# A change to a kernel

A Trainium2 kernel in raw Bass. Each change is traced through the code before it is run; then its result is given, and at the end why.

## The inputs

From the reference program:

~~~python
D_MODEL = 1024
BATCH = 1
SEQ = 256
DEPTH = 2
DEC_BATCH = 1
DEC_SEQ = 1024
PAST_LEN = 512
GRID_W = 64
DN_DK = 128
DN_DV = 128
DN_HEADS = (D_MODEL // 2) // DN_DV
DN_WIDTH = DN_HEADS * DN_DV
DN_CHUNK = 64
CONV_W = 3
SC_GROUPS = 4
SC_WIDTH = D_MODEL // 4
FO_GROUPS = 4
FO_GROUP_W = (D_MODEL // 4) // FO_GROUPS
FO_WIDTH = FO_GROUPS * FO_GROUP_W
D_MIX = DN_WIDTH + SC_WIDTH + FO_WIDTH
IN_SPLITS = (3 * DN_WIDTH, DN_WIDTH, DN_HEADS, DN_HEADS, DN_HEADS, DN_HEADS,
             SC_WIDTH, SC_WIDTH, SC_WIDTH, FO_WIDTH)
D_IN = sum(IN_SPLITS)
N_EXPERTS = 16
EC_CAPACITY = 2
D_EXPERT = 1024
N_MOD = 6
RMS_EPS = 1e-6
POS_BASE = 10000.0
kernel_name = 'hybrid_deltanet_conv_fourier_ec_diffusion_step'
_drawn_inputs = setup_inputs
def setup_inputs(seed: int = 0) -> dict:
    key = jax.random.key(seed)
    ks = jax.random.split(key, 24)
    f32 = jnp.float32
    nrm = lambda k, shape, s: jax.random.normal(k, shape, f32) * s
    dt = jnp.exp(jax.random.uniform(ks[11], (DEPTH, 2, DN_HEADS), f32,
                                    minval=math.log(1e-3), maxval=math.log(1e-1)))
    return {
        'x_prompt': nrm(ks[0], (BATCH, SEQ, D_MODEL), 1.0),
        'x_sample': nrm(ks[1], (DEC_BATCH, DEC_SEQ, D_MODEL), 1.0),
        'state_delta': nrm(ks[2], (DEC_BATCH, DEPTH, 2, DN_HEADS, DN_DK, DN_DV), DN_DK ** -0.5),
        'c': nrm(ks[3], (DEC_BATCH, D_MODEL), 1.0),
        'c_ctx': nrm(ks[4], (D_MODEL,), 1.0),
        'w_ada': nrm(ks[5], (DEPTH, D_MODEL, N_MOD * D_MODEL), 0.5 * D_MODEL ** -0.5),
        'b_ada': nrm(ks[6], (DEPTH, N_MOD * D_MODEL), 0.02),
        'norm1_w': 1.0 + nrm(ks[7], (DEPTH, D_MODEL), 0.02),
        'norm2_w': 1.0 + nrm(ks[8], (DEPTH, D_MODEL), 0.02),
        'w_in': nrm(ks[9], (DEPTH, D_MODEL, D_IN), D_MODEL ** -0.5),
        'dn_conv_w': nrm(ks[10], (DEPTH, CONV_W, 3 * DN_WIDTH), CONV_W ** -0.5),
        'dn_a_log': jnp.log(jax.random.uniform(ks[12], (DEPTH, 2, DN_HEADS), f32, minval=1.0, maxval=16.0)),
        'dn_dt_bias': jnp.log(jnp.expm1(dt)),
        'dn_norm_w': 1.0 + nrm(ks[13], (DEPTH, DN_DV), 0.02),
        'sc_conv_w': nrm(ks[14], (DEPTH, CONV_W, SC_WIDTH), CONV_W ** -0.5),
        'w_out': nrm(ks[15], (DEPTH, D_MIX, D_MODEL), D_MIX ** -0.5),
        'w_router': nrm(ks[16], (DEPTH, D_MODEL, N_EXPERTS), D_MODEL ** -0.5),
        'w_gate': nrm(ks[17], (DEPTH, N_EXPERTS, D_MODEL, D_EXPERT), D_MODEL ** -0.5),
        'w_up': nrm(ks[18], (DEPTH, N_EXPERTS, D_MODEL, D_EXPERT), D_MODEL ** -0.5),
        'w_down': nrm(ks[19], (DEPTH, N_EXPERTS, D_EXPERT, D_MODEL), D_EXPERT ** -0.5),
        'final_norm_w': 1.0 + nrm(ks[20], (D_MODEL,), 0.02),
    }
def setup_inputs(seed=0):
    import zlib
    import numpy as np
    out = dict(_drawn_inputs(seed))
    spreads = {}
    factors = {'state_delta': 5.7, 'norm2_w': 6.567, 'dn_norm_w': 8.0, 'final_norm_w': 2.945}
    for name, (base, spread) in spreads.items():
        noise = np.random.default_rng([zlib.crc32(name.encode()), seed]).standard_normal(out[name].shape)
        drawn = base * np.exp(spread * noise) if base else spread * noise
        out[name] = jnp.asarray(drawn.astype(out[name].dtype))
    for name, factor in factors.items():
        out[name] = (out[name] * factor).astype(out[name].dtype)
    return out
~~~

## The kernel

This version passes the check below. Parts that the changes do not touch are left out, as marked.

~~~python
from contextlib import ExitStack
import concourse.bass as bass
from concourse import mybir
F32 = mybir.dt.float32
BF16 = mybir.dt.bfloat16
U32 = mybir.dt.uint32
I32 = mybir.dt.int32
ALU = mybir.AluOpType
ACT = mybir.ActivationFunctionType
AX = mybir.AxisListType
ds = bass.ds
P = 128
D = 1024
KT = D // P
DEPTH = 2
LAT, CTX = 1024, 256
LT, CT = LAT // P, CTX // P
T = LT + CT
N = T * P
HEADS = 4
DNW = HEADS * P
SCW = FOW = 256
SC0 = 3 * DNW + DNW + 4 * HEADS
EXPERTS = 16
CAPL, CAPC = 2 * LAT // EXPERTS, 2 * CTX // EXPERTS
CAP = CAPL + CAPC
LEVELS = [1, 2, 4, 8, 16, 32, 64]
EPS = 1e-6
BANK = 512
R_ADA, R_N1, R_N2, R_DNC, R_SCC, R_DNN = 0, 48, 56, 64, 100, 106
ROWS = 107
SH1, SC1, G1, SH2, SC2, G2 = 0, 8, 16, 24, 32, 40
# ... lines 33 to 37 left out
def trunk(nc, x_prompt, x_sample, state_delta, c, c_ctx, w_ada, b_ada, norm1_w, norm2_w, w_in, dn_conv_w,
          dn_a_log, dn_dt_bias, dn_norm_w, sc_conv_w, w_out, w_router, w_gate, w_up, w_down, final_norm_w,
          consts, dft_lat, dft_ctx, pos_row, pos_col, y_prompt, y_sample, new_state):
    xres = nc.dram_tensor("xres", (N, D), F32, kind="Internal").ap()
    xnorm = nc.dram_tensor("xnorm", (N, D), F32, kind="Internal").ap()
    with ExitStack() as ctx:
        def sb(name, shape, dt=F32):
            return ctx.enter_context(nc.sbuf_tensor(name, shape, dt))
        def sem(name):
            return ctx.enter_context(nc.semaphore(name))
        ring = sb("ring", [P, 6 * 4096])
        hT = ring[:, 0:KT * N].rearrange("p (k n) -> p k n", k=KT)
        yT = ring[:, KT * N:2 * KT * N]
        hw = ring[:, 2 * KT * N:].rearrange("p (j k c) -> p j k c", j=4, k=KT)
        area = sb("area", [P, 19200])
        kq = area[:, 0:2560].rearrange("p (c j n) -> p c j n", j=2, n=P)
        ktok = area[:, 2560:3840].rearrange("p (c n) -> p c n", n=P)
        vtok = area[:, 3840:5120].rearrange("p (c n) -> p c n", n=P)
        zT = area[:, 5120:6400]
# ... lines 57 to 59 left out
        spare = [area[:, at:at + N] for at in range(6400, 19200, N)]
# ... lines 61 to 63 left out
        ident, ones, triF, triB = (cst[:, P * i:P * i + P] for i in range(4))
# ... lines 65 to 68 left out
        eps_col = cst[:, P * 22:P * 22 + 1]
        qscale_col = cst[:, P * 22 + 1:P * 22 + 2]
# ... lines 71 to 85 stand in the diff
        small = sb("small", [P, 64])
        tw = sb("tw", [P, 2, 17])
        ix = sb("ix", [P, 2, 17], U32)
        cur = sb("cur", [P, 2, 2])
        curi = sb("curi", [P, 2, 2], U32)
# ... lines 91 to 98 stand in the diff
        ti = area[0:EXPERTS, 17312:17312 + CAP].bitcast(U32)
        tf = area[0:EXPERTS, 17472:17472 + CAP]
        xeL = [area[:, 1024 * i:1024 * i + 1024] for i in range(2)]
# ... lines 102 to 104 left out
        yeT = area[:, 7936:9216].rearrange("p (k n) -> p k n", k=KT)
        yeL = [area[:, 9216 + 1024 * i:10240 + 1024 * i] for i in range(2)]
        yeC = [area[0:CAPC, 11264 + 1024 * i:12288 + 1024 * i] for i in range(2)]
# ... lines 108 to 113 stand in the diff
            return col.unsqueeze(len(col.shape)).to_broadcast(list(col.shape) + [n])
        def over(mat, n):
            return mat.unsqueeze(1).to_broadcast([P, n, P])
        local = []
        def lsem(name):
            s = sem(name)
            local.append(s)
            return s
        loaded = [lsem(f"loaded{i}") for i in range(8)]
        stored = lsem("stored")
        act_step, dve_step, pool_step = lsem("act_step"), lsem("dve_step"), lsem("pool_step")
        mm_a, mm_b, mm_c, mm_d, mm_e = (lsem(f"mm_{x}") for x in "abcde")
# ... lines 126 to 145 stand in the diff
        scattered = [sem("scattered_lat"), sem("scattered_ctx")]
        SCAN, PREV, SEEN, last_of, visited, n = [], {}, {}, {}, {}, 0
# ... lines 148 to 192 left out
        xres_t = xres.rearrange("(t p) d -> t p d", p=P)
        xnorm_t = xnorm.rearrange("(t p) d -> t p d", p=P)
        xs_t = x_sample[0].rearrange("(t p) d -> t p d", p=P)
# ... lines 196 to 204 left out
        def _(sp):
            def load_ring(slot, e):
                w = (wg, wu, wg, wu, wd, wd)[slot]
                half = (0, 0, 1, 1, 0, 1)[slot]
                src = w[ds(e, 1), :, 512 * half:512 * half + 512].rearrange("a (k p) f -> p (a k) f", p=P)
                sp.dma_start(ring[:, 4096 * slot:4096 * slot + 4096].rearrange("p (k f) -> p k f", k=KT),
                             src).then_inc(ring_landed[slot], 16)
# ... lines 212 to 294 stand in the diff
                            sp.wait_ge(mm_a, 8)
                        sp.dma_start(table(i, half), dft_lat[i, :, 512 * half:512 * half + 512].rearrange(
                            "(k p) c -> p k c", p=P)).then_inc(loaded[0], 16)
# ... lines 298 to 318 left out
                for s in (2, 3, 4):
                    load_ring(s, l * EXPERTS)
# ... lines 321 to 330 stand in the diff
            sp.dma_start(g1b[:, 0, :], final_norm_w.rearrange("(a d) -> a d", a=1).to_broadcast([P, D])
                         ).then_inc(loaded[0], 16)
            for t in range(T + 1):
# ... lines 334 to 338 left out
                if t >= 1:
                    sp.wait_ge(dv_b, t)
                    dst = ys_t[t - 1] if t - 1 < LT else yp_t[t - 1 - LT]
# ... lines 342 to 345 left out
        def _(pe):
            mm = nc.tensor.matmul
# ... lines 348 to 377 stand in the diff
                    for k in range(KT):
                        at = (2 + 2 * (t % 2)) * BANK + P * k
# ... lines 380 to 387 left out
                pe.wait_ge(dv_a, 1)
                mm(ps[:, BANK:BANK + 4 * T], triF, gs[:, Q_G, 0:4, :], start=True, stop=True)
# ... lines 390 to 419 stand in the diff
                    for cc in range(T):
                        last = transposes(chunks(PAB[0])[:, cc], kq[:, cc, 0])
# ... lines 422 to 454 left out
                    for i, s in enumerate(LEVELS[1:]):
# ... lines 456 to 465 left out
                        if i < 5:
                            for d in range(2):
                                pe.wait_ge(dv_e, 2 + 2 * i + d + 1)
# ... lines 469 to 474 stand in the diff
                    for step, live in SCAN:
                        for n, x, cc in live:
# ... lines 477 to 487 left out
                        for n, x, cc in live:
                            pe.wait_ge(vnew_sb, 2 * n + 2)
# ... lines 490 to 503 stand in the diff
                            pe.wait_ge(ac_a, 1)
                        if n == 3:
# ... lines 506 to 512 left out
                        if n == 7:
                            pe.wait_ge(dv_a, 3)
# ... lines 515 to 521 stand in the diff
                    for g, (a, b) in enumerate(GROUPS):
                        n = 3 * t + g
                        if n >= 2:
                            pe.wait_ge(ac_b, n - 1)
                        dst = ps[:, 2 * BANK * (n % 2):2 * BANK * (n % 2) + 2 * BANK]
                        for cc in range(a, b):
# ... lines 528 to 533 stand in the diff
                for t in range(2):
                    Y = YF(t)
                    for half in range(3):
                        lo, hi = SPANS[half]
                        dst = ps[:, (4 + n % 2) * BANK:(4 + n % 2) * BANK + hi - lo]
# ... lines 539 to 588 left out
                def gather_T(b):
                    E = epoch[b]
# ... lines 591 to 598 left out
                def slot(i):
                    return ring[:, 4096 * i:4096 * i + 4096].rearrange("p (k f) -> p k f", k=KT)
                def arrived(i):
# ... lines 602 to 608 stand in the diff
                        for m in range(KT):
                            half = m // 4
# ... lines 611 to 615 left out
                            for i in range(2):
                                at = (4 + m % 2) * BANK + CAP * i
# ... lines 618 to 635 left out
                        for m in range(KT):
# ... lines 637 to 641 left out
                            at = (6 + m % 2) * BANK
# ... lines 643 to 646 left out
                            if m % 4 == 3:
                                pe.wait_ge(E["dn_ps"], m + 1)
                                pe.sem_inc(ring_free[4 + half], 1)
# ... lines 650 to 656 stand in the diff
                meet(pe, "pe")
        @block.scalar
        def _(act):
# ... lines 660 to 671 stand in the diff
                        if t >= 1:
                            act.wait_ge(ac_a, t)
# ... lines 674 to 677 left out
                    if t >= 1:
                        u, s = t - 1, int(t - 1 >= LT)
                        act.wait_ge(mm_d, u + 1)
                        for k in range(4):
                            at = (2 + 2 * (u % 2)) * BANK + P * k
# ... lines 683 to 697 left out
                f(gs[:, Q_GL], ps[:, 2 * BANK:2 * BANK + 8 * T].rearrange("p (j t) -> p j t", t=T), ACT.Exp
                  ).then_inc(ac_c, 1)
# ... lines 700 to 723 stand in the diff
                          ).then_inc(rn, 1)
                    act.wait_ge(mm_c, 1)
# ... lines 726 to 740 left out
                    for stp, live in SCAN:
                        for n, x, cc in live:
                            act.wait_ge(vnew_ps, n + 1)
                            if stp:
                                act.wait_ge(upd_ps, PREV[n] + 1)
# ... lines 746 to 751 stand in the diff
                for t in range(2):
                    act.wait_ge(mm_a, 4 * t + 1)
# ... lines 754 to 760 left out
                for n in range(6):
                    t, (a, b) = n // 3, GROUPS[n % 3]
# ... lines 763 to 768 stand in the diff
                    act.wait_ge(po_a, t + 1)
# ... lines 770 to 786 left out
                def modulate(b):
                    E = epoch[b]
# ... lines 789 to 793 left out
                with act.Fori(0, EXPERTS // 2):
                    for b in range(2):
                        E = epoch[b]
# ... lines 797 to 828 left out
        def _(dve):
            v = nc.vector
            step = Steps(dve, dve_step)
# ... lines 832 to 834 left out
            v.memset(tw[:], 0.0)
# ... lines 836 to 861 stand in the diff
                        step(v.tensor_scalar(small[:, 10 + t:11 + t], small[:, t:t + 1], 1.0 / D, EPS, ALU.mult, ALU.add))
                        v.reciprocal(small[:, 10 + t:11 + t], small[:, 10 + t:11 + t]).then_inc(dv_a, 1)
# ... lines 864 to 906 left out
                with dve.Fori(0, HEADS) as h:
# ... lines 908 to 952 left out
                    for i in range(6):
                        for d in range(2):
                            dve.wait_ge(mm_e, 7 + 6 * i + 2 + d + 1)
# ... lines 956 to 961 stand in the diff
                    for stp, live in SCAN:
# ... lines 963 to 983 left out
                    step(v.tensor_scalar(small[:, 10:10 + T], small[:, 0:T], 1.0 / P, EPS, ALU.mult, ALU.add))
                    v.reciprocal(small[:, 10:10 + T], small[:, 10:10 + T]).then_inc(dv_b, 1)
# ... lines 986 to 995 stand in the diff
                    v.tensor_tensor(spare[1], PAB[1], spare[0], ALU.mult).then_inc(dv_a, 1)
                    dve.wait_ge(dv_a, 2 * t + 1)
                    dve.wait_ge(ac_c, t + 1)
                    for tap, (di, si) in ((0, (1, 0)), (4, (0, 1))):
                        for lo, hi in SEGS:
                            ins = v.scalar_tensor_tensor(out=spare[2][:, lo + di:hi - si], in0=spare[1][:, lo + si:hi - di],
# ... lines 1002 to 1064 left out
                def modulate(b):
                    E = epoch[b]
# ... lines 1067 to 1070 left out
                    v.tensor_tensor(xeT[b][:, :, CAPL:CAP], ps[:, 2 * BANK:2 * BANK + CAPC * KT].rearrange(
                        "p (k n) -> p k n", k=KT), spread(A2[:, :, 1], CAPC), ALU.mult).then_inc(E["moe_dve"], 1)
                    dve.wait_ge(E["moe_dve"], 1)
# ... lines 1074 to 1080 stand in the diff
                            dve.wait_ge(E["gate_sb"], m + 1)
                            at = (4 + m % 2) * BANK + CAP
                            v.tensor_tensor(hid[:, m, :], ps[:, at:at + CAP], sg[:, m % 2], ALU.mult
                                            ).then_inc(E["hid_sb"], 1)
                        dve.wait_ge(ep_go[1 - b]["dve"], 1)
                        dve.sem_clear(ep_go[1 - b]["dve"])
# ... lines 1087 to 1092 stand in the diff
                meet(dve, "dve")
            step.reset()
            dve.wait_ge(loaded[0], 16)
            for t in range(T):
# ... lines 1097 to 1102 left out
                v.scalar_tensor_tensor(out=xn[t % 2], in0=xt[t % 2], scalar=small[:, 10 + t:11 + t], in1=g1b[:, 0, :],
                                       op0=ALU.mult, op1=ALU.mult).then_inc(dv_b, 1)
        @block.gpsimd
# ... lines 1106 to 1115 stand in the diff
                        g.tensor_tensor(U[:, d], U[:, d], spread(hs[:, Q_B, d], P), ALU.mult).then_inc(po_b, 1)
                    meet_pool(pool)
# ... lines 1118 to 1123 left out
                def gather(b, e):
                    E = epoch[b]
# ... lines 1126 to 1134 left out
                for x in ("pe", "act", "dve"):
                    pool.sem_inc(ep_go[1][x], 1)
                with pool.Fori(0, EXPERTS // 2) as i:
# ... lines 1138 to 1143 stand in the diff
                                ap=curi[0:n, b, s:s + 1], axis=0), in_=src, in_offset=None,
                                compute_op=ALU.add).then_inc(scattered[s], 16)
# ... lines 1146 to 1170 left out
    row, col = i[:, None], i[None, :]
# ... lines 1172 to 1200 left out
    for i, shape in enumerate(_OUTS):
# ... lines 1202 to 1205 left out
~~~

## The check

Each version is built for the chip and then run in the instruction-level simulator with its race detector on. The run must end, and the outputs must be finite and agree with the reference within bounds. A version can fail by a data race, a semaphore race, a deadlock, NaN or inf, wrong values, a read of memory that it has not written, or a refusal by the build. The simulator fills memory that was never written with NaN and refuses most reads of bytes that still belong to an earlier tile.

## Change 1, to the kernel above

~~~diff
--- before.py
+++ after.py
@@ -71,15 +71,23 @@
         identb = sb("identb", [P, P], BF16)
         bigb = sb("bigb", [P, 2, P], BF16)
         condT = sb("condT", [P, 2, KT])
-        rows = sb("rows", [P, P])
-        cols = sb("cols", [P, P])
+        rows = ring[:, 24320:24576].rearrange("p (l n) -> p l n", l=2)
+        allcols = sb("allcols", [P, DEPTH, ROWS])
+        cols = sb("cols", [P, ROWS])
         mod = sb("mod", [P, 48, 2])
         A1 = sb("A1", [P, KT, 2])
         A2 = sb("A2", [P, KT, 2])
         g1b = sb("g1b", [P, 2, D])
+        crow = g1b[0:16, 0, 0:P]
+        modrow = g1b[0:2].rearrange("p s d -> p (s d)")
         w16 = sb("w16", [P, KT, 16])
         wr = sb("wr", [P, KT, EXPERTS])
         alog = sb("alog", [P, 2, 8])
+        def ada_buffers(region):
+            cut = region.rearrange("p (i k c) -> p i k c", i=5, k=KT)
+            return [cut[:, 0], cut[:, 1]], cut[:, 2], cut[:, 3:5].rearrange("p i k c -> p (i k) c")
+        ada_head = ada_buffers(yT[:, 4 * N:8 * N])
+        ada_moe = ada_buffers(area[:, 13632:18752])
         gs = sb("gs", [P, 8, 8, T])
         hs = sb("hs", [P, 8, 2, T])
         hcw = sb("hcw", [P, 16])
@@ -91,8 +99,9 @@
         xt = [area[:, 1024 * i:1024 * i + 1024] for i in range(2)]
         xn = [area[:, 1024 * i:1024 * i + 1024] for i in (2, 3)]
         h2T = [area[:, 1024 * i:1024 * i + 1024].rearrange("p (k n) -> p k n", k=KT) for i in (4, 5)]
-        ada = [area[:, at:at + 4096].rearrange("p (k c) -> p k c", k=KT) for at in (6400, 10496, 14592)]
-        wo = ada
+        ada0 = [ring[:, at:at + 4096].rearrange("p (k c) -> p k c", k=KT) for at in range(0, 16384, 4096)]
+        x0 = [area[:, 1024 * t:1024 * t + 1024] for t in range(LT)]
+        wo = [area[:, at:at + 4096].rearrange("p (k c) -> p k c", k=KT) for at in (6400, 10496)]
         affT = area[0:EXPERTS, 14592:14592 + N]
         work = area[0:EXPERTS, 14592 + N:14592 + 2 * N]
         tv = area[0:EXPERTS, 17152:17152 + CAP]
@@ -108,6 +117,8 @@
         sg = area[:, 13312:13632].rearrange("p (b n) -> p b n", b=2)
         ps = ctx.enter_context(nc.psum_tensor("ps", [P, 8 * BANK], F32))
         PAB = [ps[:, 0:N], ps[:, 3 * BANK:3 * BANK + N]]
+        PZ = ps[:, 4 * BANK:4 * BANK + N]
+        diag = [area[:, at:at + 1024].rearrange("p (k n) -> p k n", k=KT) for at in (4096, 5120)]
         def chunks(ap):
             return ap.rearrange("p (c n) -> p c n", n=P)
         def spread(col, n):
@@ -126,20 +137,25 @@
         dv_a, dv_b, dv_c, dv_d, dv_e, dv_f = (lsem(f"dv_{x}") for x in "abcdef")
         ac_a, ac_b, ac_c, ac_d, ac_e = (lsem(f"ac_{x}") for x in "abcde")
         po_a, po_b = lsem("po_a"), lsem("po_b")
+        ada_in = [lsem("ada_in0"), lsem("ada_in1")]
+        ada_used, ada_sums, ada_ps = lsem("ada_used"), lsem("ada_sums"), lsem("ada_ps")
         hs_ready, hcw_ready, conv0, rn, dec, lsig, dv_g = (lsem(x) for x in (
             "hs_ready", "hcw_ready", "conv0", "rn", "dec", "lsig", "dv_g"))
         ks_ps, vprime, vnew_ps, vnew_sb, upd_ps, o_half, o_done = (lsem(x) for x in (
             "ks_ps", "vprime", "vnew_ps", "vnew_sb", "upd_ps", "o_half", "o_done"))
         st = [lsem(f"st{i}") for i in range(4)]
+        rows_in = lsem("rows_in")
         arrive = sem("arrive")
         go = {x: sem(f"go_{x}") for x in ("pe", "act", "dve", "sp")}
-        hw_landed, hw_free = sem("hw_landed"), sem("hw_free")
+        hw_landed, hw_free = [sem("hw_landed"), sem("hz_landed")], [sem("hw_free"), sem("hz_free")]
+        ada_landed, ada_free = sem("ada_landed"), sem("ada_free")
         ring_landed = [sem(f"ring_landed{i}") for i in range(6)]
         ring_free = [sem(f"ring_free{i}") for i in range(6)]
         epoch = []
         for b in range(2):
             e = {n: sem(f"{n}{b}") for n in ("gathered_lat", "gathered_ctx", "xe_ps", "xe_sb", "gu_ps", "gate_sb", "hid_sb", "dn_ps",
-                                             "ye_ch", "ye_ps", "ye_sb", "moe_dve")}
+                                             "ye_ch", "ye_ps", "ye_sb", "moe_dve",
+                                             "ada_sum", "ada_ps", "ada_out")}
             epoch.append(e)
         ep_arrive = [sem(f"ep_arrive{b}") for b in range(2)]
         ep_go = [{x: sem(f"ep_go_{x}{b}") for x in ("pe", "act", "dve")} for b in range(2)]
@@ -212,83 +228,89 @@
             def take(s):
                 sp.wait_ge(s, 1)
                 sp.sem_clear(s)
+            def load_heads(l, col, part):
+                for j in (range(3), range(3, 4))[part]:
+                    sp.dma_start(hw[:, j], w_in[ds(l, 1), :, ds(col(j), P)].rearrange(
+                        "a (k p) c -> p (a k) c", p=P)).then_inc(hw_landed[part], 16)
+            def load_ada(buf, layer, m, s):
+                sp.dma_start(buf, w_ada[ds(layer, 1), :, ds(m * P, P)].rearrange("a (k p) c -> p (a k) c", p=P)
+                             ).then_inc(s, 16)
+            sp.dma_start(crow[0:8, :], c[0].rearrange("(r p) -> r p", p=P)).then_inc(loaded[0], 16)
+            sp.dma_start(crow[8:16, :], c_ctx.rearrange("(r p) -> r p", p=P)).then_inc(loaded[0], 16)
             sp.dma_start(cst[:], consts).then_inc(loaded[0], 16)
-            sp.dma_start(rows[0:8, :], c[0].rearrange("(r p) -> r p", p=P)).then_inc(loaded[0], 16)
-            sp.dma_start(rows[8:16, :], c_ctx.rearrange("(r p) -> r p", p=P)).then_inc(loaded[0], 16)
-            sp.dma_start(xres[LAT:N, :], x_prompt[0]).then_inc(stored, 16)
             for half in range(2):
-                sp.dma_start(area[64 * half:64 * half + 64, 7168:7680], pos_col).then_inc(loaded[1], 16)
+                sp.dma_start(area[64 * half:64 * half + 64, 12288:12800], pos_col).then_inc(loaded[1], 16)
             for t in range(LT):
-                b = t % 2
-                if t >= 2:
-                    sp.wait_ge(st[b], 16 * (t // 2))
-                sp.dma_start(xt[b], xs_t[t]).then_inc(loaded[2 + b], 16)
+                sp.dma_start(x0[t], xs_t[t]).then_inc(loaded[2 + t % 2], 16)
                 for half in range(2):
                     r = 2 * t + half
-                    sp.dma_start(area[64 * half:64 * half + 64, 6656 - 512 * b:7168 - 512 * b],
-                                 pos_row[r:r + 1, :].to_broadcast([64, 512])).then_inc(loaded[2 + b], 16)
+                    sp.dma_start(area[64 * half:64 * half + 64, 8192 + 512 * t:8704 + 512 * t],
+                                 pos_row[r:r + 1, :].to_broadcast([64, 512])).then_inc(loaded[2 + t % 2], 16)
+                if t % 2:
+                    j = t // 2
+                    sp.dma_start(ada0[j], w_ada[0, :, 512 * j:512 * j + 512].rearrange("(k p) c -> p k c", p=P)
+                                 ).then_inc(loaded[4 + j], 16)
+            sp.dma_start(xres[LAT:N, :], x_prompt[0]).then_inc(stored, 16)
+            for i in range(DEPTH):
+                for r0, src in ((R_ADA, b_ada), (R_N1, norm1_w), (R_N2, norm2_w), (R_DNN, dn_norm_w)):
+                    n = src.shape[1] // P
+                    sp.dma_start(rows[r0:r0 + n, i, :], src[i].rearrange("(r p) -> r p", p=P)).then_inc(rows_in, 16)
+                for r0, src in ((R_DNC, dn_conv_w), (R_SCC, sc_conv_w)):
+                    n = src.shape[1] * src.shape[2] // P
+                    sp.dma_start(rows[r0:r0 + n, i, :], src[i].rearrange("j (r p) -> (j r) p", p=P)
+                                 ).then_inc(rows_in, 16)
+            for t in range(LT):
                 sp.wait_ge(dv_a, 2 * (t + 1))
-                sp.dma_start(xres_t[t], xt[b]).then_inc(st[b], 16)
-            sp.wait_ge(stored, 16)
-            for b in range(2):
-                sp.wait_ge(st[b], 16 * LT // 2)
+                sp.dma_start(xres_t[t], x0[t]).then_inc(stored, 16)
+            sp.wait_ge(stored, 16 * (LT + 1))
             meet(sp, "sp")
             with sp.Fori(0, DEPTH) as l:
-                for r0, src in ((R_ADA, b_ada), (R_N1, norm1_w), (R_N2, norm2_w), (R_DNN, dn_norm_w)):
-                    n = src.shape[1] // P
-                    sp.dma_start(rows[r0:r0 + n, :], src[ds(l, 1), :].rearrange("a (r p) -> (a r) p", p=P)
-                                 ).then_inc(loaded[0], 16)
-                for r0, src in ((R_DNC, dn_conv_w), (R_SCC, sc_conv_w)):
-                    n = src.shape[1] * src.shape[2] // P
-                    sp.dma_start(rows[r0:r0 + n, :], src[ds(l, 1), :, :].rearrange("a j (r p) -> (a j r) p", p=P)
-                                 ).then_inc(loaded[0], 16)
-                for i, src in enumerate((dn_a_log, dn_dt_bias)):
-                    sp.dma_start(alog[:, i, :], src[ds(l, 1), :, :].rearrange("a s h -> a (s h)")
-                                 .to_broadcast([P, 8])).then_inc(loaded[0], 16)
-                sp.dma_start(w16[:], w_in[ds(l, 1), :, 4 * DNW:4 * DNW + 16].rearrange("a (k p) c -> p (a k) c", p=P)
-                             ).then_inc(loaded[1], 16)
-                sp.dma_start(wr[:], w_router[ds(l, 1), :, :].rearrange("a (k p) c -> p (a k) c", p=P)
-                             ).then_inc(loaded[1], 16)
-                def load_ada(j):
-                    if j >= 3:
-                        sp.wait_ge(mm_a, j - 2)
-                    sp.dma_start(ada[j % 3], w_ada[ds(l, 1), :, 512 * j:512 * j + 512].rearrange(
-                        "a (k p) c -> p (a k) c", p=P)).then_inc(loaded[2 + j % 3], 16)
-                for j in range(12):
-                    load_ada(j)
                 for t in range(T):
                     if t >= 2:
                         sp.wait_ge(dv_b, t - 1)
                         sp.wait_ge(ac_a, t - 1)
                     sp.dma_start(xt[t % 2], xres_t[t]).then_inc(loaded[5 + t % 2], 16)
-                sp.wait_ge(loaded[1], 32)
+                    if t == 1:
+                        for i, src in enumerate((dn_a_log, dn_dt_bias)):
+                            sp.dma_start(alog[:, i, :], src[ds(l, 1), :, :].rearrange("a s h -> a (s h)")
+                                         .to_broadcast([P, 8])).then_inc(loaded[0], 16)
+                        sp.dma_start(w16[:], w_in[ds(l, 1), :, 4 * DNW:4 * DNW + 16].rearrange(
+                            "a (k p) c -> p (a k) c", p=P)).then_inc(loaded[0], 16)
+                        sp.dma_start(wr[:], w_router[ds(l, 1), :, :].rearrange("a (k p) c -> p (a k) c", p=P)
+                                     ).then_inc(loaded[0], 16)
+                        load_heads(l, lambda j: j * DNW, 0)
+                        load_heads(l, lambda j: j * DNW, 1)
+                sp.wait_ge(loaded[0], 64)
                 meet(sp, "sp")
-                def load_heads(col):
-                    for j in range(4):
-                        sp.dma_start(hw[:, j], w_in[ds(l, 1), :, ds(col(j), P)].rearrange(
-                            "a (k p) c -> p (a k) c", p=P)).then_inc(hw_landed, 16)
-                load_heads(lambda j: j * DNW)
                 meet(sp, "sp")
                 def head(h, following):
                     for s in range(2):
                         sp.dma_start(chain[:, s, 0], sd[ds(l * 8 + h + 4 * s, 1)].rearrange("a k v -> (a k) v")
                                      ).then_inc(loaded[0], 16)
-                    take(hw_free)
-                    load_heads(following)
+                    for i in range(8):
+                        if i >= 2:
+                            sp.wait_ge(ada_used, i - 1)
+                        load_ada(ada_head[0][i % 2], l, h * 8 + (16 + i), ada_in[i % 2])
+                    take(hw_free[0])
+                    load_heads(l, following, 0)
                     sp.wait_ge(dv_f, 4 * CT)
                     for s in range(2):
                         sp.dma_start(ns[ds(l * 8 + h + 4 * s, 1)].rearrange("a k v -> (a k) v"), chain[:, 2 + s, 0]
                                      ).then_inc(stored, 16)
                     sp.wait_ge(stored, 32)
+                    take(hw_free[1])
+                    load_heads(l, following, 1)
                     meet(sp, "sp")
                 def branch(t):
                     return lambda j: SC0 + (1, 2, 0, 3)[j] * SCW + t * P
                 with sp.Fori(0, HEADS - 1) as h:
                     head(h, lambda j: h * P + (j * DNW + P))
                 head(HEADS - 1, branch(0))
-                take(hw_free)
-                load_heads(branch(1))
-                take(hw_free)
+                for part in range(2):
+                    take(hw_free[part])
+                    load_heads(l, branch(1), part)
+                for part in range(2):
+                    take(hw_free[part])
                 for i in range(2):
                     for half in range(2):
                         if (i, half) == (0, 0):
@@ -321,10 +343,15 @@
                 for i in range(4):
                     sp.wait_ge(st[i], 16 * T // 2)
                 meet(sp, "sp")
+                load_ada(ada_moe[0][0], 1 - l, 0, ada_landed)
                 with sp.Fori(1, EXPERTS) as e:
                     for s in range(6):
                         take(ring_free[s])
                         load_ring(s, l * EXPERTS + e)
+                        if s == 3:
+                            take(ada_free)
+                            load_ada(ada_moe[0][0], 1 - l, e, ada_landed)
+                take(ada_free)
                 for s in range(6):
                     take(ring_free[s])
                 meet(sp, "sp")
@@ -348,30 +375,26 @@
             def transposes(dst, src, n=P):
                 return nc.tensor.transpose(dst, src, ident[0:src.shape[0], 0:src.shape[0]])
             pe.wait_ge(loaded[0], 48)
-            transposes(ps[:, 0:16], rows[0:16, :]).then_inc(mm_a, 1)
+            transposes(ps[:, 0:16], crow).then_inc(mm_a, 1)
+            pe.wait_ge(ac_a, 1)
+            for j in range(4):
+                pe.wait_ge(loaded[4 + j], 16)
+                for k in range(KT):
+                    last = mm(ps[0:2, (1 + j) * BANK:(2 + j) * BANK], condT[:, :, k], ada0[j][:, k, :],
+                              start=(k == 0), stop=(k == KT - 1))
+                last.then_inc(mm_b, 1)
+            pe.wait_ge(rows_in, 16 * 6 * DEPTH)
+            for i in range(DEPTH):
+                last = transposes(ps[:, 5 * BANK + P * i:5 * BANK + P * i + ROWS], rows[0:ROWS, i, :])
+            last.then_inc(mm_c, 1)
+            pe.wait_ge(ac_b, 4)
+            for m in range(16):
+                last = transposes(ps[:, 6 * BANK + 2 * m:6 * BANK + 2 * m + 2], modrow[:, P * m:P * m + P])
+            last.then_inc(mm_d, 1)
             meet(pe, "pe")
             with pe.Fori(0, DEPTH) as l:
-                pe.wait_ge(loaded[0], 16 * 8)
-                transposes(ps[:, BANK:BANK + ROWS], rows[0:ROWS, :]).then_inc(mm_b, 1)
-                for j in range(12):
-                    pe.wait_ge(loaded[2 + j % 3], 16 * (j // 3 + 1))
-                    for m in range(4):
-                        col = 2 * (4 * j + m)
-                        for k in range(KT):
-                            last = mm(ps[:, col:col + 2], ada[j % 3][:, k, P * m:P * m + P], condT[:, :, k],
-                                      start=(k == 0), stop=(k == KT - 1))
-                    last.then_inc(mm_a, 1)
-                for i in range(2):
-                    pe.wait_ge(dv_c, i + 1)
-                    for k in range(KT):
-                        last = mm(ps[:, (2 + 2 * i) * BANK + P * k:(2 + 2 * i) * BANK + P * k + P], ones,
-                                  spare[2 * i + 0][:, 0:1024].rearrange("p (k n) -> p k n", k=KT)[:, k],
-                                  start=True, stop=True)
-                    last.then_inc(mm_c, 1)
                 for t in range(T):
                     pe.wait_ge(dv_b, t + 1)
-                    if t == 0:
-                        pe.wait_ge(ac_c, 2)
                     if t >= 2:
                         pe.wait_ge(dv_d, 4 * (t - 1))
                         pe.wait_ge(ac_b, 4 * (t - 1))
@@ -390,30 +413,28 @@
                 mm(ps[:, BANK + 4 * T:BANK + 8 * T], triB, gs[:, Q_G, 4:8, :], start=True, stop=True)
                 mm(ps[:, 2 * BANK:2 * BANK + 8 * T], ones, gs[:, Q_G, :, :], start=True, stop=True).then_inc(mm_b, 1)
                 meet(pe, "pe")
-                def project(j, dst):
-                    for k in range(KT):
+                def head_weights(part):
+                    pe.wait_ge(hw_landed[part], (48, 16)[part])
+                    pe.sem_clear(hw_landed[part])
+                def project(j, dst, part=range(KT)):
+                    for k in part:
                         for a, b in SPANS:
                             last = mm(dst[:, a:b], hw[:, j, k, :], hT[:, k, a:b], start=(k == 0), stop=(k == KT - 1))
                     return last
                 with pe.Fori(0, HEADS) as h:
-                    pe.wait_ge(hw_landed, 64)
-                    pe.sem_clear(hw_landed)
-                    for j in range(4):
+                    head_weights(0)
+                    for j in range(3):
                         if j >= 2:
                             pe.wait_ge(dv_a, j - 1)
                         last = project(j, PAB[j % 2])
                         last.then_inc(mm_a, 1)
+                    pe.wait_ge(mm_a, 3)
+                    pe.sem_inc(hw_free[0], 1)
                     for j in range(2):
-                        if j == 0:
-                            pe.wait_ge(mm_a, 4)
-                            pe.sem_inc(hw_free, 1)
                         pe.wait_ge(ac_b, j + 1)
-                        if j == 0:
-                            pe.wait_ge(dv_a, 3)
-                        else:
-                            pe.wait_ge(ac_c, 1)
+                        pe.wait_ge(dv_a, 2 + j)
                         for a, b in SPANS:
-                            last = mm(PAB[j][:, a:b], ones, spare[4 + j][:, a:b], start=True, stop=True)
+                            last = mm(PAB[1 - j][:, a:b], ones, spare[4 + j][:, a:b], start=True, stop=True)
                         last.then_inc(mm_b, 1)
                     pe.wait_ge(dv_b, 2)
                     pe.wait_ge(ac_d, 2)
@@ -469,6 +490,12 @@
                                 for cc in range(T):
                                     last = transposes(chunks(PAB[d])[:, cc], U[:, d, cc])
                                 last.then_inc(mm_e, 1)
+                    pe.wait_ge(ada_sums, 16)
+                    for i in range(16):
+                        last = mm(ps[:, 7 * BANK + i:7 * BANK + i + 1], ada_head[2][:, i, :], ones[:, 0:1],
+                                  start=True, stop=True)
+                    last.then_inc(ada_ps, 1)
+                    head_weights(1)
                     pe.wait_ge(po_b, 2)
                     pe.wait_ge(loaded[0], 32)
                     pe.wait_ge(dv_e, 14 + 1)
@@ -490,14 +517,24 @@
                             mm(XB(x)[:, P:2 * P], ktok[:, cc], chain[:, x, 3], start=True, stop=True)
                             mm(XB(x)[:, 0:P], QK[:, x % 2, cc], chain[:, x, 2], start=True, stop=True
                                ).then_inc(upd_ps, 1)
+                            if step >= CT:
+                                k = 2 * (step - CT) + x
+                                if k == 0:
+                                    pe.wait_ge(o_done, 4 * CT)
+                                if k < KT:
+                                    last = project(3, PZ, [k])
+                                if k == KT - 1:
+                                    last.then_inc(mm_a, 1)
+                    pe.wait_ge(mm_a, 4)
+                    pe.sem_inc(hw_free[1], 1)
                     pe.wait_ge(dv_c, 2)
                     for cc in range(T):
                         last = transposes(chunks(PAB[0])[:, cc], oo[:, cc])
                     last.then_inc(mm_c, 1)
                     meet(pe, "pe")
                 for t in range(2):
-                    pe.wait_ge(hw_landed, 64)
-                    pe.sem_clear(hw_landed)
+                    head_weights(0)
+                    head_weights(1)
                     for j in range(4):
                         n = 4 * t + j
                         if n == 2:
@@ -515,7 +552,8 @@
                         last = project(j, PAB[j % 2])
                         last.then_inc(mm_a, 1)
                     pe.wait_ge(mm_a, 4 * t + 4)
-                    pe.sem_inc(hw_free, 1)
+                    for part in range(2):
+                        pe.sem_inc(hw_free[part], 1)
                 pe.wait_ge(ac_a, 4)
                 pe.wait_ge(dv_a, 4)
                 for t in range(2):
@@ -528,6 +566,13 @@
                             last = mm(dst[:, 256 * (cc - a):256 * (cc - a) + 256],
                                       spare[4 + t][:, P * cc:P * cc + P], chdft, start=True, stop=True)
                         last.then_inc(mm_b, 1)
+                for i in range(2):
+                    pe.wait_ge(dv_c, i + 1)
+                    if i == 1:
+                        pe.wait_ge(ac_d, 1)
+                    for k in range(KT):
+                        last = mm(ps[:, 6 * BANK + P * k:6 * BANK + P * k + P], ones, diag[i][:, k], start=True, stop=True)
+                    last.then_inc(mm_d, 1)
                 pe.wait_ge(loaded[0], 16 * 6)
                 pe.wait_ge(ac_b, 6)
                 n = 0
@@ -602,7 +647,7 @@
                     pe.wait_ge(ring_landed[i], 16)
                     pe.sem_clear(ring_landed[i])
                 gather_T(0)
-                with pe.Fori(0, EXPERTS // 2):
+                with pe.Fori(0, EXPERTS // 2) as i:
                     for b in range(2):
                         E = epoch[b]
                         pe.wait_ge(E["xe_sb"], 10)
@@ -650,7 +695,13 @@
                             if m >= 1:
                                 back(m - 1)
                         back(KT - 1).then_inc(E["ye_ps"], 1)
+                        pe.wait_ge(E["ada_sum"], 2)
+                        for i in range(2):
+                            last = mm(ps[:, 4 * BANK + i:4 * BANK + i + 1], ada_moe[2][:, 2 * b + i, :], ones[:, 0:1],
+                                      start=True, stop=True)
+                        last.then_inc(E["ada_ps"], 1)
                         pe.wait_ge(E["ye_sb"], 2)
+                        pe.wait_ge(E["ada_out"], 1)
                         pe.drain().then_inc(ep_arrive[b], 1)
                 pe.wait_ge(ep_go[1]["pe"], 1)
                 pe.sem_clear(ep_go[1]["pe"])
@@ -660,12 +711,12 @@
             f = nc.scalar.activation
             step = Steps(act, act_step)
             act.wait_ge(mm_a, 1)
-            f(condT[:], ps[:, 0:16].rearrange("p (s k) -> p s k", s=2), ACT.Silu)
+            f(condT[:], ps[:, 0:16].rearrange("p (s k) -> p s k", s=2), ACT.Silu).then_inc(ac_a, 1)
+            for j in range(4):
+                act.wait_ge(mm_b, j + 1)
+                f(modrow[:, 512 * j:512 * j + 512], ps[0:2, (1 + j) * BANK:(2 + j) * BANK], ACT.Copy).then_inc(ac_b, 1)
             meet(act, "act")
             with act.Fori(0, DEPTH) as l:
-                for i in range(2):
-                    act.wait_ge(mm_c, i + 1)
-                    f(g1b[:, i, :], ps[:, (2 + 2 * i) * BANK:(4 + 2 * i) * BANK], ACT.Copy).then_inc(ac_c, 1)
                 for t in range(T + 1):
                     if t < T:
                         act.wait_ge(loaded[5 + t % 2], 16 * (t // 2 + 1))
@@ -700,24 +751,22 @@
                 meet(act, "act")
                 with act.Fori(0, HEADS) as h:
                     for j in range(4):
-                        act.wait_ge(mm_a, j + 1)
                         if j < 3:
+                            act.wait_ge(mm_a, j + 1)
                             if j == 0:
                                 act.wait_ge(hcw_ready, 1)
                             f(spare[j], PAB[j % 2], ACT.Copy, scale=hcw[:, 3 + j:4 + j]).then_inc(conv0, 1)
-                        else:
-                            f(zT, PAB[1], ACT.Silu).then_inc(ac_c, 1)
                         if j >= 1:
                             i = j - 1
                             act.wait_ge(dv_a, i + 1)
                             dst = (kq[:, :, 1], kq[:, :, 0], chunks(spare[3]))[i]
                             f(dst, chunks(spare[i]), ACT.Silu).then_inc(ac_a, 1)
-                    act.wait_ge(ac_a, 2)
-                    for i in range(2):
-                        f(chunks(spare[4 + i]), kq[:, :, 1 - i], ACT.Square).then_inc(ac_b, 1)
+                            if i < 2:
+                                act.wait_ge(ac_a, i + 1)
+                                f(chunks(spare[4 + i]), kq[:, :, 1 - i], ACT.Square).then_inc(ac_b, 1)
                     for i in range(2):
                         act.wait_ge(mm_b, i + 1)
-                        f(spare[6 + i], PAB[i], ACT.Ln, bias=eps_col).then_inc(ac_d, 1)
+                        f(spare[6 + i], PAB[1 - i], ACT.Ln, bias=eps_col).then_inc(ac_d, 1)
                     for i in range(2):
                         act.wait_ge(ac_d, i + 1)
                         f(spare[6 + i], spare[6 + i], ACT.Exp, scale=-0.5, bias=(qscale_col if i == 0 else 0.0)
@@ -746,6 +795,8 @@
                             f(chain[:, x, 3], XB(x)[:, 2 * P:3 * P], ACT.Copy, scale=hs[:, Q_END, x % 2, cc:cc + 1]
                               ).then_inc(vnew_sb, 1)
                             f(chain[:, x, 2], XB(x)[:, 2 * P:3 * P], ACT.Copy).then_inc(vnew_sb, 1)
+                    act.wait_ge(mm_a, 4)
+                    f(zT, PZ, ACT.Silu).then_inc(ac_c, 1)
                     act.wait_ge(dv_b, 3)
                     f(small[:, 20:20 + T], small[:, 10:10 + T], ACT.Sqrt).then_inc(ac_b, 1)
                     meet(act, "act")
@@ -763,6 +814,9 @@
                     act.wait_ge(mm_b, n + 1)
                     f(YF(t)[:, a:b], ps[:, 2 * BANK * (n % 2):2 * BANK * (n % 2) + 256 * (b - a)].rearrange(
                         "p (c n) -> p c n", n=256), ACT.Copy).then_inc(ac_b, 1)
+                for i in range(2):
+                    act.wait_ge(mm_d, i + 1)
+                    f(g1b[:, i, :], ps[:, 6 * BANK:8 * BANK], ACT.Copy).then_inc(ac_d, 1)
                 meet(act, "act")
                 for t in range(T):
                     s = int(t >= LT)
@@ -836,26 +890,24 @@
             v.memset(ix[:], 0)
             dve.wait_ge(loaded[1], 32)
             for t in range(LT):
-                b = t % 2
-                dve.wait_ge(loaded[2 + b], 48 * (t // 2 + 1))
-                v.tensor_tensor(xt[b][:, 0:512], xt[b][:, 0:512], area[:, 6656 - 512 * b:7168 - 512 * b], ALU.add
+                dve.wait_ge(loaded[2 + t % 2], 48 * (t // 2 + 1))
+                v.tensor_tensor(x0[t][:, 0:512], x0[t][:, 0:512], area[:, 8192 + 512 * t:8704 + 512 * t], ALU.add
                                 ).then_inc(dv_a, 1)
-                v.tensor_tensor(xt[b][:, 512:1024], xt[b][:, 512:1024], area[:, 7168:7680], ALU.add
+                v.tensor_tensor(x0[t][:, 512:1024], x0[t][:, 512:1024], area[:, 12288:12800], ALU.add
                                 ).then_inc(dv_a, 1)
+            dve.wait_ge(mm_c, 1)
+            v.tensor_copy(allcols[:], ps[:, 5 * BANK:5 * BANK + 2 * P].rearrange("p (l n) -> p l n", l=2)[:, :, 0:ROWS]
+                          ).then_inc(dv_b, 1)
+            dve.wait_ge(mm_d, 1)
+            dve.wait_ge(dv_b, 1)
+            v.tensor_tensor(mod[:, 0:16, :], ps[:, 6 * BANK:6 * BANK + 32].rearrange("p (m s) -> p m s", s=2),
+                            spread(allcols[:, 0, 0:16], 2), ALU.add)
             meet(dve, "dve")
             with dve.Fori(0, DEPTH) as l:
                 step.reset()
-                dve.wait_ge(mm_b, 1)
-                step(v.tensor_copy(cols[:, 0:ROWS], ps[:, BANK:BANK + ROWS]))
-                dve.wait_ge(mm_a, 12)
-                step(v.tensor_tensor(mod[:], ps[:, 0:96].rearrange("p (m s) -> p m s", s=2),
-                                     spread(cols[:, 0:48], 2), ALU.add))
-                for A, sc, r in ((A1, SC1, R_N1), (A2, SC2, R_N2)):
-                    step(v.scalar_tensor_tensor(out=A[:], in0=mod[:, sc:sc + KT, :], scalar=1.0,
-                                                in1=spread(cols[:, r:r + KT], 2), op0=ALU.add, op1=ALU.mult))
-                for i in range(2):
-                    v.tensor_tensor(spare[2 * i][:, 0:1024].rearrange("p (k n) -> p k n", k=KT), over(ident, KT),
-                                    spread(mod[:, G1:G1 + KT, i], P), ALU.mult).then_inc(dv_c, 1)
+                step(v.tensor_copy(cols[:], allcols[:, ds(l, 1), :].rearrange("p a n -> p (a n)")))
+                step(v.scalar_tensor_tensor(out=A1[:], in0=mod[:, SC1:SC1 + KT, :], scalar=1.0,
+                                            in1=spread(cols[:, R_N1:R_N1 + KT], 2), op0=ALU.add, op1=ALU.mult))
                 for t in range(T + 1):
                     if t < T:
                         dve.wait_ge(ac_a, t + 1)
@@ -956,6 +1008,9 @@
                             v.copy_predicated(U[:, d], over((upper, lower)[d][i + 1], T), chunks(PAB[d])
                                               ).then_inc(dv_e, 1)
                     dve.wait_ge(mm_e, 7 + 6 * 5 + 4)
+                    dve.wait_ge(ada_ps, 1)
+                    v.tensor_tensor(mod[:, ds(h * 8 + 16, 8), :], ps[:, 7 * BANK:7 * BANK + 16].rearrange(
+                        "p (m s) -> p m s", s=2), spread(cols[:, ds(h * 8 + 16, 8)], 2), ALU.add)
                     v.memset(oo, 0.0)
                     v.memset(chain[:, 2:4, 0], 0.0).then_inc(dv_e, 1)
                     dve.wait_ge(dv_e, 15)
@@ -986,10 +1041,16 @@
                     dve.wait_ge(ac_b, 3)
                     v.tensor_tensor(oo, oo, spread(small[:, 20:20 + T], P), ALU.mult).then_inc(dv_c, 1)
                     dve.wait_ge(mm_c, 3)
+                    dve.wait_ge(ac_c, 1)
                     v.scalar_tensor_tensor(out=yT[:, ds(h * N, N)], in0=PAB[0], scalar=cols[:, R_DNN:R_DNN + 1],
                                            in1=zT, op0=ALU.mult, op1=ALU.mult)
                     meet(dve, "dve")
                 step.reset()
+                v.scalar_tensor_tensor(out=A2[:], in0=mod[:, SC2:SC2 + KT, :], scalar=1.0,
+                                       in1=spread(cols[:, R_N2:R_N2 + KT], 2), op0=ALU.add, op1=ALU.mult)
+                for i in range(2):
+                    v.tensor_tensor(diag[i], over(ident, KT), spread(mod[:, G1:G1 + KT, i], P), ALU.mult
+                                    ).then_inc(dv_c, 1)
                 for t in range(2):
                     dve.wait_ge(mm_a, 4 * t + 2)
                     dve.wait_ge(ac_a, 2 * t + 1)
@@ -1074,7 +1135,7 @@
                     v.tensor_tensor(xeT[b][:, :, CAPL:CAP], xeT[b][:, :, CAPL:CAP],
                                     spread(mod[:, SH2:SH2 + KT, 1], CAPC), ALU.add).then_inc(E["xe_sb"], 2)
                 modulate(0)
-                with dve.Fori(0, EXPERTS // 2):
+                with dve.Fori(0, EXPERTS // 2) as i:
                     for b in range(2):
                         E = epoch[b]
                         for m in range(KT):
@@ -1087,6 +1148,11 @@
                         modulate(1 - b)
                         dve.wait_ge(E["ye_ps"], 1)
                         v.tensor_scalar(yeL[b], ps[:, 0:D], cur[:, b, 0:1], None, ALU.mult).then_inc(E["ye_sb"], 1)
+                        dve.wait_ge(E["ada_ps"], 1)
+                        v.tensor_tensor(mod[:, ds(i * 2 + b, 1), :].rearrange("p a s -> p (a s)"),
+                                        ps[:, 4 * BANK:4 * BANK + 2],
+                                        allcols[:, ds(1 - l, 1), ds(i * 2 + b, 1)].rearrange("p a m -> p (a m)")
+                                        .to_broadcast([P, 2]), ALU.add).then_inc(E["ada_out"], 1)
                         dve.drain().then_inc(ep_arrive[b], 1)
                 dve.wait_ge(ep_go[1]["dve"], 1)
                 dve.sem_clear(ep_go[1]["dve"])
@@ -1106,10 +1172,31 @@
         def _(pool):
             g = nc.gpsimd
             meet_pool(pool)
+            def ada_tile(buf, prod, sums, at, done, chain_sem, n0):
+                n = n0
+                def then(ins):
+                    nonlocal n
+                    n += 1
+                    ins.then_inc(chain_sem, 1)
+                    pool.wait_ge(chain_sem, n)
+                for s in range(2):
+                    then(g.tensor_tensor(prod, buf, spread(condT[:, s, :], P), ALU.mult))
+                    then(g.tensor_tensor(prod[:, 0:4], prod[:, 0:4], prod[:, 4:8], ALU.add))
+                    then(g.tensor_tensor(prod[:, 0:2], prod[:, 0:2], prod[:, 2:4], ALU.add))
+                    g.tensor_tensor(sums[:, at + s, :], prod[:, 0], prod[:, 1], ALU.add).then_inc(done, 1)
+                return n
             with pool.Fori(0, DEPTH) as l:
                 meet_pool(pool)
                 meet_pool(pool)
                 with pool.Fori(0, HEADS):
+                    n = 0
+                    for i in range(8):
+                        pool.wait_ge(ada_in[i % 2], 16 * (i // 2 + 1))
+                        if i:
+                            pool.wait_ge(ada_sums, 2 * i)
+                        n = ada_tile(ada_head[0][i % 2], ada_head[1], ada_head[2], 2 * i, ada_sums, pool_step, n)
+                        pool.wait_ge(ada_sums, 2 * i + 2)
+                        pool.sem_inc(ada_used, 1)
                     for d in range(2):
                         pool.wait_ge(dv_e, 13 + d)
                         pool.wait_ge(hs_ready, 1)
@@ -1138,6 +1225,12 @@
                     for b in range(2):
                         E = epoch[b]
                         gather(1 - b, i * 2 + (b + 1))
+                        pool.wait_ge(ada_landed, 16)
+                        pool.sem_clear(ada_landed)
+                        ada_tile(ada_moe[0][0], ada_moe[1], ada_moe[2], 2 * b, E["ada_sum"], pool_step, 0)
+                        pool.wait_ge(E["ada_sum"], 2)
+                        pool.sem_clear(pool_step)
+                        pool.sem_inc(ada_free, 1)
                         pool.wait_ge(E["ye_sb"], 2)
                         for s, (src, n) in enumerate(((yeL[b], CAPL), (yeC[b], CAPC))):
                             g.indirect_dma_start(out=xres, out_offset=bass.IndirectOffsetOnAxis(
~~~

### Trace

1. The hunks in order.
- Buffers: `rows` moves to `ring[:, 24320:24576]`. `allcols` is new, `crow` and `modrow` live in `g1b`, `ada_head` is at ring 15360:20480 and `ada_moe` at area 13632:18752.
- `ada0` is ring 0:16384, `x0` is area 0:8192, `wo` has two tiles.
- PSUM: `PZ` covers banks 4 to 6. `diag` is area 4096:6144.
- Semaphores: `ada_in`, `ada_used`, `ada_sums`, `ada_ps`, `rows_in`, `ada_landed`, `ada_free`, split `hw_landed`/`hw_free`, and epoch `ada_sum`, `ada_ps`, `ada_out`.
- SP: the prologue loads all of x0, ada0 and rows. The layer loop loses its ada loads, `head` gains them, and the MoE loop loads one tile per expert.
- PE: prologue matmuls, the `PAB[1 - j]` swap, ada sums in bank 7, project 3 inside the scan, `diag` matmuls, MoE sums in bank 4.
- ACT: prologue `modrow` copies, later `zT`, later `g1b`.
- DVE: x0 adds, `allcols`, `mod` in pieces, `A2` and `diag` after the heads.
- Pool: `ada_tile` in heads and experts.

2. Static overlaps. `rows` lies inside `hw[:, 3]`, and the first head load is inside the layer loop after `meet(sp, "sp")`, while PE transposes `rows` before its own meet. Closed. `ada0` ends at 16384, below 24320. `x0` ends at 8192, row positions run from 8192 to 12288, and column positions from 12288 to 12800. `yT[:, 4 * N:8 * N]` starts past head 3's end (4N). `ada_moe` starts at 13632, where `sg` ends; its overlap with `affT`, `tv` and `ti` is with routing data, and the load follows a meet.

3. Are all 107 rows written? 48 + 8 + 8 + 36 + 6 + 1 = 107. There are 12 DMAs, or 192, and PE waits `16 * 6 * DEPTH` = 192, the full total. No partial wait is taken on `rows_in`. Closed.

4. Prologue matmuls. `condT[:, :, k]` is [128, 2] and `ada0[j][:, k, :]` is [128, 512]; the output is 2 partitions by 512 fp32, one bank. Banks 1 to 4 take j = 0..3. Each `ada0[j]` has its own `loaded[4 + j]`. ACT copies bank 1+j after `mm_b` j+1. `modrow` overwrites `crow` only after the transpose that `mm_a` signals. Transposes go to banks 5 and 6, and DVE waits `mm_c` and `mm_d`. Values: 16 tiles of 128 make mod 0..15, with bias `allcols[:, 0, 0:16]`. Correct.

5. The x0 loads. The old loop had `if t >= 2: sp.wait_ge(st[b], 16 * (t // 2))` before reuse, and both that wait and the buffer reuse are removed. SP now issues, for t = 0..7, three DMAs each with `.then_inc(loaded[2 + t % 2], 16)`, with no wait anywhere in the loop.
- t = 0: three DMAs on `loaded[2]`, making 48 in total.
- t = 1: three on `loaded[3]`, then ada0[0] on `loaded[4]`.
- t = 2: three more on `loaded[2]`, issued without waiting for t = 0. Its total is 96.
- t = 4: 144. t = 6: 192.
DVE waits `loaded[2 + t % 2], 48 * (t // 2 + 1)`: 48 at t = 0, 96 at t = 2, 144 at t = 4 and 192 at t = 6.

6. Can 48 at t = 0 be reached without all of t = 0's bytes? Each DMA adds its 16 piecewise from up to 16 SDMA engines that finish independently. The Trainium skill's DMA page says completion is not FIFO per issuing engine, and that two DMAs in flight on one semaphore let the later one's early increments fill the count. For instance, twelve engines may have added for all three loads of t = 0, which makes 36, and for `x0[2]`, which makes 12, while the other four have added nothing: the sum is 48 while four engines' share of `x0[0]` is outstanding. The [64, 512] position loads and the 512 KiB x0 loads differ in size, which widens the spread.

7. Does another line order them? The ada0 loads between t = 1 and t = 2 use other semaphores, and SP does not wait on them. The `dv_a` waits come in a later loop, after every load is issued. DVE's wait on `loaded[1], 32` is for the column positions. Only the last waits (t = 6 and 7, at 192) cover everything; waits at 48, 96 and 144 can be met by different increments. This stays open and is a fault. The old code passed because t = 2's increments were impossible until t = 0's wait had been satisfied: `st[0]` needs the store, and the store needs `dv_a` 2.

8. Comparison with the head's ada loads. `ada_in[i % 2]` also counts cumulatively, but i = 2 waits `ada_used` 1, which Pool raises after its wait on `ada_in[0]` at 16 for tile 0. At i = 7 the wait is `ada_used` 6, so tile 5 is done and `ada_in[1]` stands at 48. One DMA per semaphore is in flight. Closed.

9. `ada_tile`. Eight products are folded 8→4→2→1, each step with a wait on `pool_step`. The last add reads `prod[:, 0]` and `prod[:, 1]`, and the next s overwrites `prod` on the same partitions; each Pool core handles its own 16 partitions in turn, so the write-after-read stays in one core. In the head n reaches 48 and `ada_sums` 16, as PE waits. Nothing touches PSUM from Pool.

10. Head handshakes. Part 0 carries 3 DMAs (48) and part 1 carries 1 (16), matching `(48, 16)[part]`, and each is waited at its full total. PE clears landed before it raises `hw_free[part]`, and SP loads after the take. Four head trips plus two branch trips give six raises per part, against six takes. Closed.

11. PSUM in the head. Ones-matmul j = 0 writes `PAB[1]` after `dv_a` 2, and j = 1 writes `PAB[0]` after `dv_a` 3. Bank 7 is read by DVE before the memset that brings `dv_e` to 15, and PE waits 15 before the scan. Project 3 starts at step 2 once `o_done` is 4*CT = 8; k runs 0..7 over steps 2..5. The lines that place `XB` are left out, so its banks against `PZ` are undecided here. DVE waits `ac_c` 1 before it reads `zT`.

12. After the heads. `diag` overlays `vtok` and `zT` past the head meet. Banks 6 and 7 are rewritten for i = 1 only after `ac_d` 1. `mod` 16..47 is complete by head 3, before `A2` (32..39) and G1 (16..23) are read.

13. Experts. There is one initial load plus 15 in the loop, 16 Pool consumptions, and 15 + 1 takes of `ada_free`. `ada_landed` is cleared before `ada_free` is raised. Writes to mod 0..15 do not meet SH2 at 24..31. Bank 4 was last read for m = 6 before `hid_sb`, and PE waits `ada_out` before the epoch closes. No cycle appears.

14. Weighing: the step 7 fault is in the prologue, met before any other part, and structural on every schedule: six of the eight waits on `loaded[2]` and `loaded[3]` can be met by increments of a later tile's DMAs. Stale x0 data would be its consequence, but the ambiguous wait itself comes first. The forecast is a semaphore race on `loaded[2]` in the initial x0 loads.

Verdict before the run: it fails with a semaphore race (chance of passing: 8 in 100).

### Result

The version failed with a semaphore race.

~~~text
SemaphoreRace: DVE (I-3808) waits for semaphore $102 loaded2 >= 48, which can be met by SP (I-57) (incremented it to 16), SP (I-58) (incremented it to 32), SP (I-59) (incremented it to 48) and also by SP (I-66) (incremented it to 96), SP (I-71) (incremented it to 112), SP (I-72) (incremented it to 128): on hardware the wait may pass after either.
~~~

## Trying a fix

Steps 5 to 7 of the trace already found this fault. In the message, DVE's wait for `loaded2 >= 48` is tile 0's; SP's I-57 to I-59 bring the count to 48, and I-66, I-71 and I-72, a later tile's loads, bring it to 128. A repair needs one semaphore per x0 tile.

~~~diff
--- before.py
+++ after.py
@@ -146,4 +146,5 @@
         st = [lsem(f"st{i}") for i in range(4)]
         rows_in = lsem("rows_in")
+        x0_in = loaded[2:4] + st + ada_in
         arrive = sem("arrive")
         go = {x: sem(f"go_{x}") for x in ("pe", "act", "dve", "sp")}
@@ -242,9 +243,9 @@
                 sp.dma_start(area[64 * half:64 * half + 64, 12288:12800], pos_col).then_inc(loaded[1], 16)
             for t in range(LT):
-                sp.dma_start(x0[t], xs_t[t]).then_inc(loaded[2 + t % 2], 16)
+                sp.dma_start(x0[t], xs_t[t]).then_inc(x0_in[t], 16)
                 for half in range(2):
                     r = 2 * t + half
                     sp.dma_start(area[64 * half:64 * half + 64, 8192 + 512 * t:8704 + 512 * t],
-                                 pos_row[r:r + 1, :].to_broadcast([64, 512])).then_inc(loaded[2 + t % 2], 16)
+                                 pos_row[r:r + 1, :].to_broadcast([64, 512])).then_inc(x0_in[t], 16)
                 if t % 2:
                     j = t // 2
@@ -891,5 +892,5 @@
             dve.wait_ge(loaded[1], 32)
             for t in range(LT):
-                dve.wait_ge(loaded[2 + t % 2], 48 * (t // 2 + 1))
+                dve.wait_ge(x0_in[t], 48)
                 v.tensor_tensor(x0[t][:, 0:512], x0[t][:, 0:512], area[:, 8192 + 512 * t:8704 + 512 * t], ALU.add
                                 ).then_inc(dv_a, 1)
~~~

Each tile's three DMAs now own a semaphore, and DVE waits for their full total of 48, so no later tile can fill the count. The eight are `loaded[2:4]`, the four of `st` and the two of `ada_in`, all otherwise idle in the prologue and likely cleared at its meet like every entry of `local`. The main risk is a second fault in the head or expert parts that this early stop hid. Chance of passing: 72 in 100.

The patched version failed with a data race.

~~~text
RaceCondition: Single-core race (core 0)
WRITE(ring) without proper synchronization with prior op READ(ring) which is Pool instruction #9, but this WRITE is only synchronized with Pool instructions through #8.
Prior Instruction I-4947 :  PL TensorTensor wait:S[pool_step]>=3 out=[dt.float32@ring_set+18432:[[24576, 128], [1, 128]]] in=[dt.float32@ring_set+17408:[[24576, 128], [1, 128]], dt.float32@ring_set+17536:[[24576, 128], [1, 128]]] op=AluOpType.add  update:S[ada_sums]++1
Current Instruction I-4948 :  PL TensorTensor out=[dt.float32@ring_set+17408:[[24576, 128], [1, 1024]]] in=[dt.float32@ring_set+15360:[[24576, 128], [1, 1024]], dt.float32@condT_set+8:[[16, 128], [1, 8], [0, 128]]] op=AluOpType.mult  update:S[pool_step]++1
~~~

### A second try, on top of the first

The first fault is gone: the run now passes the x0 waits and stops at one they hid. Pool's I-4947, an add in `ada_tile`, waits `pool_step` 3, reads `prod[:, 0]` and `prod[:, 1]` at ring 17408 and 17536, and increments `ada_sums`. I-4948, the product of s = 1, then overwrites `prod` from 17408. `then` waited only on `pool_step`, so Pool instructions are synchronized through #8, while the read is #9. Change 1 left the `sums` add outside `then`, with no wait between the two values of s; trace step 9 wrongly closed this. A repair has to wait on `done` after each add. Three chained steps precede each add, so `n // 3` is 2i + 1 and 2i + 2 in a head and 1 and 2 in an expert epoch. Placing it in `ada_tile` covers both callers.

~~~diff
--- before.py
+++ after.py
@@ -1186,4 +1186,5 @@
                     then(g.tensor_tensor(prod[:, 0:2], prod[:, 0:2], prod[:, 2:4], ALU.add))
                     g.tensor_tensor(sums[:, at + s, :], prod[:, 0], prod[:, 1], ALU.add).then_inc(done, 1)
+                    pool.wait_ge(done, n // 3)
                 return n
             with pool.Fori(0, DEPTH) as l:
~~~

The product of s = 1 now starts after the add that reads `prod` has completed. In the heads n reaches 48 and the last wait is for 16, the full count of `ada_sums`; in an expert epoch n ends at 6 and the wait is for 2. Only Pool raises `done`, so no deadlock follows. What remains is a later fault, such as `XB` against `PZ` or `pool_step` in the left-out gather lines. Chance of passing: 72 in 100.

The patched version passed the check.

The run confirms that the race detector accepts both patches together; the patched version was not run on a chip. Separate semaphores cure the x0 fault and keep all loads in flight. The first try's "a later tile's loads" is false: I-66 is tile 2's, I-71 and I-72 are tile 4's. Its "needs one semaphore per x0 tile" is too strict: a wait that holds tile t + 2's loads until DVE's wait for tile t has passed would also do. Its clearing of `st` and `ada_in` rests on the left-out `meet_pool`. The added Pool wait gives up overlap between the two s passes; after s = 1 it repeats the callers' waits. So the second try's "has to wait on `done` after each add" is too strict: the wait after s = 0 is enough, and passing that add through `then` would order it too, if the counts were adjusted. This wait meets the check's rule; nothing printed shows that a chip needs it.

## Why change 1 failed

The rule for the first fault is on the Trainium skill's DMA page: a load's 16 increments arrive engine by engine, so loads in flight on one semaphore can fill each other's count. In the passing kernel `sp.wait_ge(dv_a, 2 * (t + 1))` stood in the same loop as the loads, so SP issued no later tile's loads before both DVE adds of the current tile; that alone kept them behind DVE's wait. `sp.wait_ge(st[b], 16 * (t // 2))` also held tile 2's loads until tile 0 was stored. The change removed the `st[b]` wait and moved the `dv_a` wait to a later loop. A chip would be exposed too: the page records stale partitions from this pattern.

The second fault is a write after a read on one engine. The check counts a Pool instruction as finished only through a semaphore wait or an explicit drain, so `prod` needs one of them between its last reader and its next writer. The code before the change had no `ada_tile`. By the skill's GPSIMD page, a core starts an instruction after its own share of the one before. Both instructions start at partition 0, so each core meets only its own partitions: the run shows the check's rule, and no wrong value on a chip.

The trace in hindsight. The forecast was right about the first fault. Steps 5 to 7 decided it: no wait between tiles, cumulative thresholds, and the lost order behind `dv_a`. Step 7 reached that order only through `st[b]` and the store, and missed that the old loop's `dv_a` wait was enough by itself. The ambiguity at 96 and 144 follows from the same code but is not named in the message. Step 9's "each step with a wait on `pool_step`" is false for the last add, which raises `done` and is not passed through `then`. Step 9 accepted the reuse of `prod` without a wait because it "stays in one core"; that may hold for a chip, but the check refused it, so the step should not have counted it as safe for this run. Step 11 rested on left-out lines for `XB`, and its "k runs 0..7 over steps 2..5" on the unprinted `SCAN`. The patched version passes with the head and expert handshakes of steps 8, 10 and 13 unchanged, so they satisfy the check.

To carry over. When a change gives each DMA load its own buffer and drops or moves the waits between loads, check whether one of them also kept later loads off a shared, cumulatively counted semaphore. If so, keep a wait that orders the later loads after the earlier group's wait, give each group its own semaphore waited at its full total, or wait for the total of all loads in flight on the shared one. In a new chain of Pool instructions over one scratch buffer, check the write after the last read as well: the race detector wants a wait or an explicit drain there too.
